# A change to a kernel

A Trainium2 kernel in raw Bass. Each change is traced through the code before it is run; then its result is given, and at the end why.

## The inputs

From the reference program:

~~~python
D_MODEL = 1024
BATCH = 1
SEQ = 1024
DEPTH = 1
DEC_BATCH = 1
DEC_SEQ = 32
PAST_LEN = 512
CHUNK = 64
N_META = 16
Q_BLOCK = 128
META_PAD = Q_BLOCK - N_META
RET_HEADS = 4
RET_QK_DIM = D_MODEL // 8
RET_V_DIM = D_MODEL // 4
RET_QK_W = RET_HEADS * RET_QK_DIM
RET_V_W = RET_HEADS * RET_V_DIM
FOX_HEADS = 8
FOX_DIM = D_MODEL // 8
FOX_W = FOX_HEADS * FOX_DIM
D_FF = 4 * D_MODEL
ROPE_BASE = 10000.0
EPS = 1e-6
NEG_INF = -1e30
IN_SIZES = (RET_QK_W, RET_QK_W, RET_V_W, RET_V_W, FOX_W, FOX_W, FOX_W, FOX_HEADS, D_MODEL, D_MODEL)
IN_W = 2 * RET_QK_W + 2 * RET_V_W + 3 * FOX_W + FOX_HEADS + 2 * D_MODEL
kernel_name = "hybrid_retention_fox_stream_step"
_drawn_inputs = setup_inputs
def setup_inputs(seed: int = 0) -> dict:
    key = jax.random.key(seed)
    ks = jax.random.split(key, 20)
    nrm = jax.random.normal
    x_prompt = nrm(ks[0], (BATCH, SEQ, D_MODEL), jnp.float32)
    x_sample = nrm(ks[1], (DEC_BATCH, DEC_SEQ, D_MODEL), jnp.float32)
    state_ret = 0.3 * nrm(ks[2], (DEPTH, DEC_BATCH, RET_HEADS, RET_QK_DIM, RET_V_DIM), jnp.float32)
    cache_fox_k = nrm(ks[3], (DEPTH, DEC_BATCH, PAST_LEN, FOX_HEADS, FOX_DIM), jnp.float32)
    cache_fox_v = nrm(ks[4], (DEPTH, DEC_BATCH, PAST_LEN, FOX_HEADS, FOX_DIM), jnp.float32)
    b_forget = jnp.linspace(1.0, 5.0, FOX_HEADS, dtype=jnp.float32)[None, :] + 0.1 * nrm(ks[5], (DEPTH, FOX_HEADS), jnp.float32)
    cache_fox_logf = jax.nn.log_sigmoid(
        b_forget[:, None, None, :] + 0.5 * nrm(ks[6], (DEPTH, DEC_BATCH, PAST_LEN, FOX_HEADS), jnp.float32))
    meta_tokens = nrm(ks[7], (N_META, D_MODEL), jnp.float32)
    norm1_g = 1.0 + 0.02 * nrm(ks[8], (DEPTH, D_MODEL), jnp.float32)
    w_in = nrm(ks[9], (DEPTH, D_MODEL, IN_W), jnp.float32) * D_MODEL ** -0.5
    q_norm_g = 1.0 + 0.02 * nrm(ks[10], (DEPTH, FOX_DIM), jnp.float32)
    k_norm_g = 1.0 + 0.02 * nrm(ks[11], (DEPTH, FOX_DIM), jnp.float32)
    ret_gn_g = 1.0 + 0.02 * nrm(ks[12], (DEPTH, RET_V_W), jnp.float32)
    w_ret_out = nrm(ks[13], (DEPTH, RET_V_W, D_MODEL), jnp.float32) * RET_V_W ** -0.5
    w_fox_out = nrm(ks[14], (DEPTH, FOX_W, D_MODEL), jnp.float32) * FOX_W ** -0.5
    w_o = nrm(ks[15], (DEPTH, D_MODEL, D_MODEL), jnp.float32) * D_MODEL ** -0.5
    norm2_g = 1.0 + 0.02 * nrm(ks[16], (DEPTH, D_MODEL), jnp.float32)
    w_ff1 = nrm(ks[17], (DEPTH, D_MODEL, D_FF), jnp.float32) * D_MODEL ** -0.5
    w_ff2 = nrm(ks[18], (DEPTH, D_FF, D_MODEL), jnp.float32) * D_FF ** -0.5
    return {"x_prompt": x_prompt, "x_sample": x_sample, "state_ret": state_ret,
            "cache_fox_k": cache_fox_k, "cache_fox_v": cache_fox_v, "cache_fox_logf": cache_fox_logf,
            "meta_tokens": meta_tokens, "norm1_g": norm1_g, "w_in": w_in, "b_forget": b_forget,
            "q_norm_g": q_norm_g, "k_norm_g": k_norm_g, "ret_gn_g": ret_gn_g,
            "w_ret_out": w_ret_out, "w_fox_out": w_fox_out, "w_o": w_o, "norm2_g": norm2_g,
            "w_ff1": w_ff1, "w_ff2": w_ff2}
def setup_inputs(seed=0):
    import zlib
    import numpy as np
    out = dict(_drawn_inputs(seed))
    spreads = {}
    factors = {'q_norm_g': 186.898, 'ret_gn_g': 22.17, 'norm2_g': 9.279}
    for name, (base, spread) in spreads.items():
        noise = np.random.default_rng([zlib.crc32(name.encode()), seed]).standard_normal(out[name].shape)
        drawn = base * np.exp(spread * noise) if base else spread * noise
        out[name] = __import__('jax').numpy.asarray(drawn.astype(out[name].dtype))
    for name, factor in factors.items():
        out[name] = (out[name] * factor).astype(out[name].dtype)
    return out
~~~

## The kernel

This version passes the check below. Parts that the changes do not touch are left out, as marked.

~~~python
from contextlib import ExitStack
import concourse.bass as bass
from concourse import mybir
F32 = mybir.dt.float32
F32R = mybir.dt.float32r
ALU = mybir.AluOpType
ACT = mybir.ActivationFunctionType
AX = mybir.AxisListType
P = 128
D = 1024
KC = D // P
SEQ = 1024
NT = SEQ // P
NS = 32
NM = 16
NPAST = 512
# ... lines 17 to 23 stand in the diff
RV = 256
EPS = 1e-6
SCALE = float(P) ** -0.5
NEG = -1e30
W_RQ, W_RV, W_RG, W_FQ, W_FK, W_FV, W_FF, W_GA, W_GB = 0, 1024, 2048, 3072, 4096, 5120, 6144, 6152, 7176
UNIT = 1024
NB = 2
MB = 6
def hybrid_step(nc, x_prompt, x_sample, state_ret, cache_k, cache_v, cache_logf, meta, norm1_g, w_in,
# ... lines 33 to 36 left out
    def sb(name, shape, dt=F32, stack=ctx):
        return stack.enter_context(nc.sbuf_tensor(name, shape, dt))
    def sem(name):
        return ctx.enter_context(nc.semaphore(name))
    def wait(eng, s, value):
        if not isinstance(value, int) or value > 0:
            eng.wait_ge(s, value)
# ... lines 44 to 49 left out
    win = w_in.rearrange("l (k p) n -> p (l k) n", p=P)
# ... lines 51 to 59 left out
    pk = p_k.rearrange("l b t h d -> (l b t) (h d)")
    pv = p_v.rearrange("l b t h d -> (l b t) (h d)")
    plf = p_logf.rearrange("l b t h -> (l b t) h")
    sk = s_k.rearrange("l b t h d -> (l b t) (h d)")
    sv = s_v.rearrange("l b t h d -> (l b t) (h d)")
    slf = s_logf.rearrange("l b t h -> (l b t) h")
    def dram(name, shape, dt=F32):
        return nc.dram_tensor(name, shape, dt, kind="Internal").ap()
    pq = dram("q_rows", (NM + SEQ, D))
    sq = dram("q_rows_sample", (NS, D))
    prv = dram("rv_rows", (NM + SEQ, D))
    srv = dram("rv_rows_sample", (NS, D))
    rot = dram("rotated", (8, P, TALL))
    gates = dram("gates", (3 * KC, P, TOUT))
# ... lines 74 to 87 stand in the diff
    mx = sb("neg_max", [P, 2])
    lsum = sb("row_sum", [P, 2])
    linv = sb("row_sum_inv", [P, 2])
    bfT = sb("b_forget_col", [FH, 1])
# ... lines 92 to 104 stand in the diff
        ("probs", [P, 2, SEQ + NM], F32), ("fqT", [P, TOUT], F32), ("probsT", [P, NT + 1, P], F32),
        ("fkcT", [P, NPAST], F32), ("rot_tmp", [P, 2, 2, 360], F32), ("fkT", [P, SEQ + NM + NS], F32),
        ("fq_rows", [P, NT, P], F32), ("few_rows", [P, P], F32), ("fk_rows", [P, NT, P], F32),
        ("fk_rows_c", [P, NC, P], F32),
        ("negc_rows", [P, SEQ + NM + NPAST + NS], F32), ("fv_rows", [P, NT, P], F32), ("fv_rows_m", [P, P], F32), ("fv_rows_s", [P, P], F32),
        ("fv_rows_c", [P, NC, P], F32),
        ("fox_stage", [P, TOUT], F32), ("ret_loads", [P, 3848], F32), ("negc_masked", [P, TOUT], F32)])
    (_, mT, state, sTd, kd, qg, rvrow, rvm, rvs, yraw, bns, rgT, _, s0s, rqT, rkT, dec) = arena([
        ("stage_kept", [P, 2, TALL], F32), ("merged_T", [P, KC, TOUT], F32), ("ret_state", [P, RV], F32),
        ("scores_T", [P, 2, P], F32), ("k_decayed", [P, 2, P], F32), ("q_decayed", [P, 2, P], F32),
        ("rv_rows_sb", [P, NT, RV], F32), ("rv_rows_m", [NM, RV], F32), ("rv_rows_s", [NS, RV], F32),
        ("y_raw", [P, NQ, RV], F32), ("bn_stats", [P, NQ, 8], F32), ("ret_gate_T", [P, 2, TOUT], F32),
        ("attention_end", [P, 312], F32), ("sample_state", [P, RV], F32), ("rqT", [P, TALL], F32),
        ("rkT", [P, TALL], F32), ("decay", [P, 264], F32)])
    _, _, _, araw0, _, araw1 = arena([
        ("stage_kept2", [P, 2, TALL], F32), ("merged_T_kept", [P, KC, TOUT], F32), ("ret_state_kept", [P, RV], F32),
        ("ret_out_back0", [P, 3, TOUT], F32), ("x_again_kept", [P, 5216], F32), ("ret_out_back1", [P, 3, TOUT], F32)])
    _, _, yT, xrow, ssq, mtmp = arena([
# ... lines 123 to 125 left out
    _, rt, _, hsq = arena([("to_roots", [P, 19040], F32), ("roots", [P, 6, 352], F32), ("sums_kept", [P, TOUT], F32),
                           ("h_squares", [P, 2, 352], F32)])
    _, yout = arena([("to_y_rows", [P, 19040], F32), ("y_rows", [P, 2, D], F32)])
# ... lines 129 to 131 left out
    pt = ctx.enter_context(nc.psum_tensor("ps_turn", [P, 2, 512], F32))
    with ExitStack() as narrow:
        pd = narrow.enter_context(nc.psum_tensor("ps_dense", [P, NB, 512], F32))
        ps = narrow.enter_context(nc.psum_tensor("ps_scores", [P, 3 * 512], F32))
        po = narrow.enter_context(nc.psum_tensor("ps_out", [P, 512], F32))
    pm = ctx.enter_context(nc.psum_tensor("ps_mlp", [P, MB, 512], F32))
# ... lines 138 to 143 stand in the diff
    pad_ok = sem("pad_zeroed")
    x_in = [sem(f"x_landed{i}") for i in range(NQ)]
    dch = sem("dve_chain")
    a_ssq = sem("ssq_ready")
    a_root = sem("root_ready")
# ... lines 149 to 151 left out
    a_hi = sem("act_hi_ready")
    a_lo = sem("act_lo_ready")
    T3 = [(0, 358), (358, 358), (716, 356)]
    O3 = [(0, 352), (352, 352), (704, 352)]
    class At:
        def __init__(self, first, step=0, i=None):
            self.first, self.step, self.i = first, step, i
        def __add__(self, k):
            return At(self.first + k, self.step, self.i)
        def __sub__(self, k):
            return self + (-k)
        def mod(self, m):
            assert self.i is None or self.step % m == 0
            return self.first % m
        def times(self, m, plus=0):
            return At(self.first * m + plus, self.step * m, self.i).v
# ... lines 168 to 177 stand in the diff
    U_WO, N_WO = U_RET + 8, N_RET + 24
    U_MLP, N_MLP = U_WO + 8, N_WO + 24
# ... lines 180 to 183 left out
    ST_STRIP = 48
    ST_TURN = ST_STRIP * STRIPS
    ST_GB = ST_TURN + 64 * FH
    ST_RET = ST_GB + 16 * 8
    def wide(n):
# ... lines 189 to 196 stand in the diff
        sp.dma_start(raw[:, u.mod(2), :].rearrange("p (k m) -> p k m", k=k), src).then_inc(w_in_s[u.mod(2)], 16)
# ... lines 198 to 213 stand in the diff
            lhs, rhs = ((b, hi), (a, lo), (a, hi))[x % 3]
            mm = nc.tensor.matmul(bank(n)[:, 0:w], lhs[:, k, m0:m0 + P], rhs[:, k, c:c + w],
                                  start=(x == 0), stop=(x == 3 * kc - 1))
        if part == parts - 1:
# ... lines 218 to 232 stand in the diff
        chain[0] = chain[0] + 1
        dve.wait_ge(dch, chain[0].v)
    def root_end(dve, w, scale, chain, c0=0):
        v, r, rr, e, t, o = (stat[:, x, c0:c0 + w] for x in (1, 2, 3, 4, 6, 5))
        link(dve, nc.vector.reciprocal(rr, r), chain)
        link(dve, nc.vector.tensor_tensor(e, rr, rr, ALU.mult), chain)
        link(dve, nc.vector.tensor_tensor(t, e, v, ALU.mult), chain)
        link(dve, nc.vector.tensor_scalar(e, t, -0.5, 1.5, ALU.mult, ALU.add), chain)
        link(dve, nc.vector.scalar_tensor_tensor(o, rr, scale, e, ALU.mult, ALU.mult), chain)
    def turn_rows_pe(pe, rows_ap, i, a_base, norm_base):
        pe.wait_ge(v_norm, norm_base + i + 1)
        for g in range(2):
            wait(pe, a_lo, a_base + max(2 * i + g - 1, 0))
            for c in range(4):
                mm = nc.tensor.transpose(pt[:, g, c * P:c * P + P],
# ... lines 248 to 253 left out
    def resplit_lo(dve, j, src, base):
        c, w = O3[j]
        for k in range(KC):
            dve.wait_ge(a_hi, base + KC * j + k + 1)
            nc.vector.tensor_tensor(xl[:, k, c:c + w], src[k][:, c:c + w], xh[:, k, c:c + w], ALU.subtract).then_inc(a_lo, 1)
        if j == 2:
            dve.wait_ge(a_lo, base + 3 * KC)
# ... lines 261 to 265 left out
    m_rows = [mT[:, k, :] for k in range(KC)]
# ... lines 267 to 281 stand in the diff
            out.append((-1, q, len(out) % 2))
# ... lines 283 to 301 left out
    NKEY = SEQ + NM
# ... lines 303 to 318 left out
    S_ROWS = slice(P - NS, P)
# ... lines 320 to 331 left out
    CH = [(TOUT, NM)] + [(i * P, P) for i in range(NT)] + [(SEQ, NS)]
# ... lines 333 to 336 left out
    RT_GROUPS.append((None, [(0, NT, P), (1, NT, P)]))
# ... lines 338 to 344 stand in the diff
    unit_v = sem("rotated_ready")
# ... lines 346 to 349 left out
    lf_st = sem("logf_stored")
# ... lines 351 to 353 left out
    s_read = sem("scores_read")
# ... lines 355 to 388 left out
    def _(sp):
        sp.dma_start(ident[:], c_ident).then_inc(const_in, 16)
        def load_xrows(i):
            sp.dma_start(xt[:, i, :], xp[i * P:(i + 1) * P, :]).then_inc(x_in[i], 16)
        for i in range(3):
            load_xrows(i)
        sp.dma_start(g1[:], norm1_g[0].partition_broadcast(P)).then_inc(const_in, 16)
        sp.dma_start(maskf[:], c_mask).then_inc(const_in, 16)
# ... lines 397 to 425 stand in the diff
                             (krow[:], pk[NM:, hc].rearrange("(i p) d -> p i d", p=P)), (mix[64:64 + NM, :], pk[0:NM, hc]),
                             (mix[32:32 + NS, :], sk[:, hc]), (kcrow[:], ck[:, hc].rearrange("(i p) d -> p i d", p=P))):
                sp.dma_start(dst, src).then_inc(ld_qk, 16)
        def load_v(h):
            hc = bass.ds(h.times(P), P)
            for dst, src in ((vrow[:], pv[NM:, hc].rearrange("(i p) d -> p i d", p=P)), (vmrow[0:NM, :], pv[0:NM, hc]),
                             (vsrow[0:NS, :], sv[:, hc]), (vcrow[:], cv[:, hc].rearrange("(i p) d -> p i d", p=P))):
                sp.dma_start(dst, src).then_inc(ld_v, 16)
            row = negc[bass.ds(h.v, 1), :].rearrange("a n -> (a n)")
            sp.dma_start(ncr[:], row.partition_broadcast(P)).then_inc(ld_n, 16)
# ... lines 436 to 448 stand in the diff
            turn_unit(h + 1, 0)
# ... lines 450 to 558 left out
        sp.wait_ge(lf_st, 64)
        sp.wait_ge(stored, ST_RET)
# ... lines 561 to 596 stand in the diff
            for b in range(2):
                h = At(b, 2, i)
                pool.wait_ge(unit_v, h.times(1, 1))
                pool.dma_start(row_of(rot, h), stage[:, b, :]).then_inc(stored, 16)
                pool.wait_ge(stored, h.times(64, ST_TURN + 16))
                pool.wait_ge(bank_free, h.times(9, N_TURN + 6))
                pool.dma_start(row_of(gates, h, 3, 0), stage[:, 1 - b, 0:TOUT]).then_inc(stored, 16)
                pool.wait_ge(stored, h.times(64, ST_TURN + 32))
                pool.wait_ge(o_read, h.times(9, O0 + 9))
                pool.dma_start(row_of(foxT, h), fst[:]).then_inc(stored, 16)
                pool.wait_ge(stored, h.times(64, ST_TURN + 48))
# ... lines 608 to 632 left out
        for half in range(2):
            with pool.Fori(0, 2) as i:
                ret_head(At(2 * half, 1, i), half == 0)
    @block.tensor
    def _(pe):
# ... lines 638 to 656 stand in the diff
                mm = nc.tensor.transpose(pt[0:FH, 0, c * P:c * P + P], crow[:, c, :], ident[:])
            mm.then_inc(t_done[0], 1)
            pe.wait_ge(lf_ok, 1)
            for i in range(NQ):
# ... lines 661 to 673 stand in the diff
            pe.wait_ge(t_read[bank], h.times(PER_BANK[bank], T_READ0[bank] + nth(g)))
            if j < 0:
                for src, c, n in turn_prologue(blocks)[0]:
                    mm = nc.tensor.transpose(pt[:, bank, c:c + n], src, ident[0:n, 0:n])
            else:
                for x, b in enumerate(blocks):
                    p = prob[:, j % 2, prob_col(j, b):prob_col(j, b) + P]
                    if j == NT:
                        mm = nc.tensor.matmul(pt[:, bank, x * NS:x * NS + NS], p, ident[:, S_ROWS], start=True, stop=True)
                    else:
                        mm = nc.tensor.transpose(pt[:, bank, x * P:x * P + P], p, ident[:])
# ... lines 685 to 874 left out
        def turn_y(i):
# ... lines 876 to 879 left out
            for g in range(2):
                wait(pe, (y_rd, y_ra)[g], i)
                for c in range(4):
                    mm = nc.tensor.transpose(pt[:, g, c * P:c * P + P], yT[:, 4 * g + c, t], ident[:])
# ... lines 884 to 899 left out
    def _(act):
        def square1(i):
            act.wait_ge(x_in[i], 16 if i < NT else 32)
            wait(act, a_ssq, i - 1)
            nc.scalar.activation(xsq[:, i % 2, :], xt[:, i, :], ACT.Square, accum_out=stat[:, 0, i:i + 1]).then_inc(a_ssq, 1)
# ... lines 905 to 933 stand in the diff
            act.wait_ge(e_done, 1)
            nc.scalar.activation(lfc[:, 1, :], lfc[:, 0, :], ACT.Ln, bias=1.0).then_inc(lf_e, 1)
        def logf_rows():
# ... lines 937 to 970 stand in the diff
            nc.scalar.activation(prob[m, j % 2, 0:n], prob[m, j % 2, 0:n], ACT.Exp, bias=mx[m, j % 2:j % 2 + 1],
                                 accum_out=lsum[m, j % 2:j % 2 + 1]).then_inc(e_done, 1)
        def reads(h, gs):
            for g in gs:
                if GROUPS[g][2] == 1:
                    act.wait_ge(t_done[1], h.times(PER_BANK[1], T_ATT[1] + nth(g) + 1))
                    read_group(lambda o, i_: nc.scalar.copy(o, i_), g).then_inc(t_read[1], 1)
        def turn_split(h, x):
            split_hi(act, At(U_TURN + 3 * h.first + x, 3 * h.step, h.i),
                     At(N_TURN + 9 * h.first + 3 * x - 6, 9 * h.step, h.i))
        with act.Fori(0, FH // 2) as i:
            for b in range(2):
                h = At(b, 2, i)
                reads(h, range(6))
# ... lines 985 to 991 left out
        def open_gate(x, i=None, step=0):
            act.wait_ge(g_in[x % 2], At(16 * (x // 2 + 1), 8 * step, i).v)
# ... lines 994 to 1110 left out
    def _(dve):
        ch = [At(0)]
        dve.wait_ge(const_in, 48)
        def norm1_batch(b):
# ... lines 1115 to 1117 left out
            dve.wait_ge(a_root, b + 1)
            root_end(dve, 3, 1.0, ch, 3 * b)
        def norm_row(i, src, dst, gain, t_base):
# ... lines 1121 to 1123 left out
            nc.vector.scalar_tensor_tensor(dst[:, i % 2, :], src[:, i, :], stat[:, 5, i:i + 1], gain[:],
                                           ALU.mult, ALU.mult).then_inc(v_norm, 1)
        def forget_read(j):
            c, w = T3[j]
# ... lines 1128 to 1156 stand in the diff
            dve.wait_ge(small_in, 80)
            dve.wait_ge(lf_e, 1)
            link(dve, nc.vector.memset(lfc[:, 0, :], 1.0), ch)
            nc.vector.scalar_tensor_tensor(lf[:], lf[:], 0.0, lfc[:, 1, :], ALU.min, ALU.subtract).then_inc(lf_ok, 1)
# ... lines 1161 to 1163 left out
            nc.vector.tensor_copy(cst[:, NKEY:NKEY + NPAST], pt[0:FH, 0, :]).then_inc(t_read[0], 1)
            dve.wait_ge(t_read[0], 1)
            nc.vector.tensor_tensor_scan(cst[:, 0:NM], one[:, 0:NM], lf[:, TOUT:TALL], 0.0, ALU.mult, ALU.add).then_inc(o_read, 1)
            dve.wait_ge(o_read, 1)
# ... lines 1168 to 1199 stand in the diff
                dve.wait_ge(t_done[1], NQ + 1)
                dve.wait_ge(a_ssq, NQ)
# ... lines 1202 to 1218 stand in the diff
                dve.wait_ge(ld_n, h.times(16, 16))
                blocks = [P, NT, P]
                nc.vector.tensor_tensor(ncm[:, 0:SEQ].rearrange("p (b w) -> p b w", w=P),
                                        ncr[:, NM:NKEY].rearrange("p (b w) -> p b w", w=P),
# ... lines 1223 to 1251 left out
        def turn_read(h, t):
# ... lines 1253 to 1260 left out
            if x:
                nc.vector.tensor_copy(stage[:, slot, c:c + w], z).then_inc(bank_free, 1)
# ... lines 1263 to 1265 left out
            nc.vector.tensor_tensor(tmp[0:64, 1, 0:w], z[64:P], sinT[64:P, c:c + w], ALU.mult)
            nc.vector.tensor_tensor(tmp[64:P, 1, 0:w], z[0:64], sinT[0:64, c:c + w], ALU.mult).then_inc(bank_free, 1)
            dve.wait_ge(bank_free, (n + 1).v)
            ins = nc.vector.tensor_tensor(stage[:, slot, c:c + w], tmp[:, 0, 0:w], tmp[:, 1, 0:w], ALU.add)
            if j == 2:
                ins.then_inc(unit_v, 1)
        c0 = ch[0]
        with dve.Fori(0, FH // 2) as i:
            for b in range(2):
                h = At(b, 2, i)
                ch[0] = At(c0.first + 10 * b, 20, i)
                reads(h, range(3))
# ... lines 1278 to 1296 left out
        ch[0] = At(c0.first + 10 * FH)
# ... lines 1298 to 1331 left out
        def ret_head(r, fox):
# ... lines 1333 to 1361 left out
            ret_bd(r, NCH - 1)
# ... lines 1363 to 1369 stand in the diff
                m = P if i < NT else NS
                ins = nc.vector.tensor_scalar(yraw[0:m, i, :], yraw[0:m, i, :], bns[0:m, i, 6:7], stat[0:m, 5, i:i + 1],
                                              ALU.subtract, ALU.mult)
            ins.then_inc(r_n, 1)
# ... lines 1374 to 1376 left out
            for q, (e, tiles) in enumerate(RT_GROUPS):
                dve.wait_ge(r_t, r.times(5, q + 1))
                gain = lambda ee: gnT[:, bass.ds(r.times(2, ee), 1)]
                if e is not None:
                    t0 = tiles[0][1] * P
                    ins = nc.vector.scalar_tensor_tensor(rgT[:, e, t0:t0 + 512], pt[:, q % 2, :], gain(e),
                                                         rgT[:, e, t0:t0 + 512], ALU.mult, ALU.mult)
                else:
                    for ee in range(2):
                        ins = nc.vector.scalar_tensor_tensor(rgT[:, ee, SEQ:TOUT], pt[:, q % 2, P * ee:P * ee + NS],
# ... lines 1387 to 1543 left out
    cos, sin = np.cos(ang).astype(f).T, np.sin(ang).astype(f).T
    cosT = np.concatenate([cos, cos], 0)
    sinT = np.concatenate([sin, -sin], 0)
# ... lines 1547 to 1576 left out
~~~

## The check

Each version is built for the chip and then run in the instruction-level simulator with its race detector on. The run must end, and the outputs must be finite and agree with the reference within bounds. A version can fail by a data race, a semaphore race, a deadlock, NaN or inf, wrong values, a read of memory that it has not written, or a refusal by the build. The simulator fills memory that was never written with NaN and refuses most reads of bytes that still belong to an earlier tile.

## Change 1, to the kernel above

~~~diff
--- before.py
+++ after.py
@@ -17,7 +17,6 @@
 NC = NPAST // P
 TOUT = SEQ + NS
 TALL = TOUT + NM
-TPAD = (NT + 1) * P
 NQ = NT + 1
 FH = 8
 RH = 4
@@ -74,14 +73,14 @@
     negc = dram("neg_cumsum", (FH, SEQ + NM + NPAST + NS))
     foxT = dram("fox_out_T", (KC, P, TOUT))
     retT = dram("ret_out_T", (KC, P, TOUT))
-    xh = sb("act_hi", [P, KC, TPAD], F32R)
-    xl = sb("act_lo", [P, KC, TPAD], F32R)
+    xh = sb("act_hi", [P, KC, TALL], F32R)
+    xl = sb("act_lo", [P, KC, TALL], F32R)
     raw = sb("w_raw", [P, 2, UNIT])
     wh = sb("w_hi", [P, 4, UNIT], F32R)
     wl = sb("w_lo", [P, 4, UNIT], F32R)
     ident = sb("ident", [P, P])
     maskf = sb("mask", [P, P])
-    stat = sb("stat", [P, 8, 18])
+    stat = sb("stat", [P, 8, 36])
     gnT = sb("gn_gain", [P, KC])
     g2T = sb("norm2_gain", [P, KC])
     ones = sb("ones", [P, P])
@@ -92,13 +91,15 @@
     def arena(sizes):
         with ExitStack() as s:
             return [sb(n, shape, dt, s) for n, shape, dt in sizes]
-    xt, xn, g1, xsq = arena([("x_rows", [P, NQ, D], F32), ("xn_rows", [P, 2, D], F32), ("norm1_bc", [P, D], F32), ("x_squares", [P, 2, D], F32)])
-    lfc, cosT, sinT, gq, gk, cst, crow, lfr, ncum, _, junk, lf, _, rows = arena([
-        ("lf_tmp", [FH, 2, TALL], F32), ("cos", [P, TALL], F32), ("sin", [P, TALL], F32),
-        ("gq_bc", [P, P], F32), ("gk_bc", [P, P], F32), ("cumsum", [FH, TALL + NPAST], F32),
-        ("cache_lf_rows", [P, NC, FH], F32), ("logf_rows", [P, NQ, FH], F32),
-        ("neg_cumsum_sb", [FH, SEQ + NM + NPAST + NS], F32), ("norm1_end", [P, 6520], F32),
-        ("row_squares", [P, 18, P], F32), ("logf_T", [FH, TALL], F32), ("values_end", [P, 208], F32), ("strip_rows", [P, 2, NQ, 256], F32)])
+    xsq, xn, _, xt, g1 = arena([("x_squares", [P, 2, D], F32), ("xn_rows", [P, 2, D], F32), ("rows_even_first", [P, 7208], F32),
+                                ("x_rows", [P, NQ, D], F32), ("norm1_bc", [P, D], F32)])
+    wxh, _, cosT, sinT, rows0, wxl, gq, gk, crow, lfr, _, lfc, cst, junk, lf, _, rows1, xq = arena([
+        ("w_hi_more", [P, 2, UNIT], F32R), ("stage_end", [P, 96], F32), ("cos", [P, TALL], F32), ("sin", [P, TALL], F32),
+        ("rows_even", [P, NQ, 512], F32), ("w_lo_more", [P, 2, UNIT], F32R), ("gq_bc", [P, P], F32), ("gk_bc", [P, P], F32),
+        ("cache_lf_rows", [P, NC, FH], F32), ("logf_rows", [P, NQ, FH], F32), ("to_loads", [P, 296], F32),
+        ("lf_tmp", [FH, 2, TALL], F32), ("cumsum", [FH, SEQ + NM + NPAST + NS], F32), ("row_squares", [P, 2, 4, P], F32),
+        ("logf_T", [FH, TALL], F32), ("loads_end", [P, 240], F32), ("rows_odd", [P, NQ, 512], F32), ("x_last", [P, KC, P], F32R)])
+    rows = (rows0, rows1)
     (stage, _, _, prob, qT, pT, kcT, rtmp, kT, qrow, mix, krow, kcrow, ncr, vrow, vmrow, vsrow, vcrow,
      fst, _, ncm) = arena([
         ("stage", [P, 2, TALL], F32), ("cos_kept", [P, TALL], F32), ("sin_kept", [P, TALL], F32),
@@ -138,6 +139,7 @@
     w_in_s = [sem(f"w_landed{i}") for i in range(2)]
     w_hi_s = sem("w_hi_ready")
     w_lo_s = sem("w_lo_ready")
+    w_free = sem("strip_weights_used")
     mm_done = sem("dense_done")
     bank_free = sem("dense_read")
     const_in = sem("const_landed")
@@ -168,10 +170,10 @@
         @property
         def v(self):
             return self.first if self.i is None else self.i * self.step + self.first
-    STRIPS = 16
-    U_FF, N_FF = 2, NQ
+    STRIPS = 8
+    U_FF, N_FF = 4, NQ
     U_STRIP, N_STRIP = 1, 3
-    U_TURN, N_TURN = U_STRIP + 2 * STRIPS, N_STRIP + NQ * STRIPS
+    U_TURN, N_TURN = U_STRIP + 4 * STRIPS, N_STRIP + NQ * STRIPS
     U_GB, N_GB = U_TURN + 3 * FH, N_TURN + 9 * FH
     U_FOX, N_FOX = U_GB + 8, N_GB + 24
     U_RET, N_RET = U_FOX + 8, N_FOX + 24
@@ -189,8 +191,18 @@
         return n.first >= N_WO
     def bank(n):
         return pm[:, (n - N_WO + NB).mod(MB)] if wide(n) else pd[:, n.mod(NB)]
+    def strip_unit(s, j):
+        return At(U_STRIP + 4 * s + j if s else j)
+    def strip_n(s):
+        return N_STRIP + NQ * s if s else 0
     def ring(u):
-        return 1 + (u.first - U_TURN) % 3 if U_TURN <= u.first < U_GB else u.mod(4)
+        if u.first < U_TURN:
+            return (0, 2, 3, 1, 4, 5)[u.first % 6]
+        return 1 + (u.first - U_TURN) % 3 if u.first < U_GB else u.mod(4)
+    def slot_hi(x):
+        return wh[:, x, :] if x < 4 else wxh[:, x - 4, :]
+    def slot_lo(x):
+        return wl[:, x, :] if x < 4 else wxl[:, x - 4, :]
     def load_unit(sp, u, src):
         wait(sp, w_lo_s, (u - 1).v)
         k = src.shape[1]
@@ -198,16 +210,20 @@
     def split_hi(act, u, n):
         act.wait_ge(w_in_s[u.mod(2)], At(u.first // 2, u.step // 2, u.i).times(16, 16))
         wait(act, mm_done, n.v)
-        nc.scalar.copy(wh[:, ring(u), :], raw[:, u.mod(2), :]).then_inc(w_hi_s, 1)
+        nc.scalar.copy(slot_hi(ring(u)), raw[:, u.mod(2), :]).then_inc(w_hi_s, 1)
+    def split_hi_early(act, u, uses):
+        act.wait_ge(w_in_s[u.mod(2)], u.first // 2 * 16 + 16)
+        act.wait_ge(w_free, uses)
+        nc.scalar.copy(slot_hi(ring(u)), raw[:, u.mod(2), :]).then_inc(w_hi_s, 1)
     def split_lo(dve, u):
         dve.wait_ge(w_hi_s, (u + 1).v)
-        nc.vector.tensor_tensor(wl[:, ring(u), :], raw[:, u.mod(2), :], wh[:, ring(u), :],
+        nc.vector.tensor_tensor(slot_lo(ring(u)), raw[:, u.mod(2), :], slot_hi(ring(u)),
                                 ALU.subtract).then_inc(w_lo_s, 1)
     def turned_piece(pe, n, us, c, w, part, hi=xh, lo=xl, kc=KC, m0=0, parts=3):
         if part == 0:
             wait(pe, bank_free, (n - ((MB if wide(n) else NB) - 1)).v)
         width = UNIT // kc
-        a, b = (x[:, us, :].rearrange("p (k m) -> p k m", m=width) for x in (wh, wl))
+        a, b = (x.rearrange("p (k m) -> p k m", m=width) for x in (slot_hi(us), slot_lo(us)))
         each = 3 * kc // parts
         for x in range(part * each, (part + 1) * each):
             k = x // 3
@@ -218,15 +234,21 @@
             mm.then_inc(mm_done, 1)
     def turned_step(pe, n, us, c, w, **kw):
         turned_piece(pe, n, us, c, w, 0, parts=1, **kw)
-    def strip_step(pe, n, u, i):
-        wait(pe, bank_free, (n - 1).v)
+    def strip_step(pe, s, i):
+        n = At(strip_n(s) + i)
+        wait(pe, bank_free, n.first - 1)
+        out = pd[:, n.mod(NB), :]
         for k in range(KC):
-            us = (u + k // 4).mod(4)
-            a, b = (x[:, us, 256 * (k % 4):256 * (k % 4) + 256] for x in (wh, wl))
+            u = strip_unit(s, k // 2)
+            if i == 0 and k % 2 == 0:
+                pe.wait_ge(w_lo_s, u.first + 1)
+            a, b = (x(ring(u))[:, 512 * (k % 2):512 * (k % 2) + 512] for x in (slot_hi, slot_lo))
             t = slice(i * P, i * P + P)
-            for q, (lhs, rhs) in enumerate(((xh, b), (xl, a), (xh, a))):
-                mm = nc.tensor.matmul(pd[:, n.mod(NB), 0:256], lhs[:, k, t], rhs,
-                                      start=(k == 0 and q == 0), stop=(k == KC - 1 and q == 2))
+            pairs = ((xq[:, k, :], b), (xq[:, k, :], a)) if i == NT else ((xh[:, k, t], b), (xl[:, k, t], a), (xh[:, k, t], a))
+            for q, (lhs, rhs) in enumerate(pairs):
+                mm = nc.tensor.matmul(out, lhs, rhs, start=(k == 0 and q == 0), stop=(k == KC - 1 and q == len(pairs) - 1))
+            if i == NT and k in (1, 3, 5):
+                mm.then_inc(w_free, 1)
         mm.then_inc(mm_done, 1)
     def link(dve, ins, chain):
         ins.then_inc(dch, 1)
@@ -267,15 +289,26 @@
     ret_rows = [(araw0, araw1)[k // 3][:, k % 3, :] for k in range(6)] + [rgT[:, e, :] for e in range(2)]
     def act_cols(x, i, g):
         return x[:, 4 * g:4 * g + 4, i * P:i * P + P]
+    LAST = NS + NM
     def turn_rows_act(act, i, t_base):
         for g in range(2):
             act.wait_ge(t_done[g], t_base[g] + i + 1)
-            nc.scalar.copy(act_cols(xh, i, g), pt[:, g, :].rearrange("p (c t) -> p c t", c=4)).then_inc(a_hi, 1)
+            z = pt[:, g, :].rearrange("p (c t) -> p c t", c=4)
+            if i < NT:
+                nc.scalar.copy(act_cols(xh, i, g), z).then_inc(a_hi, 1)
+                continue
+            nc.scalar.copy(xh[:, 4 * g:4 * g + 4, SEQ:], z[:, :, 0:LAST])
+            nc.scalar.copy(xq[:, 4 * g:4 * g + 4, 0:64], z[:, :, 0:64]).then_inc(a_hi, 1)
     def turn_rows_dve(dve, i, h_base):
         for g in range(2):
             dve.wait_ge(a_hi, h_base + 2 * i + g + 1)
-            nc.vector.tensor_tensor(act_cols(xl, i, g), pt[:, g, :].rearrange("p (c t) -> p c t", c=4),
-                                    act_cols(xh, i, g), ALU.subtract).then_inc(a_lo, 1)
+            z = pt[:, g, :].rearrange("p (c t) -> p c t", c=4)
+            if i < NT:
+                nc.vector.tensor_tensor(act_cols(xl, i, g), z, act_cols(xh, i, g), ALU.subtract).then_inc(a_lo, 1)
+                continue
+            ks = slice(4 * g, 4 * g + 4)
+            nc.vector.tensor_tensor(xl[:, ks, SEQ:], z[:, :, 0:LAST], xh[:, ks, SEQ:], ALU.subtract)
+            nc.vector.tensor_tensor(xq[:, ks, 64:P], z[:, :, 0:64], xq[:, ks, 0:64], ALU.subtract).then_inc(a_lo, 1)
     def att_groups():
         out = []
         for q in range(6):
@@ -338,7 +371,7 @@
     bf_in = sem("b_forget_landed")
     small_in = sem("small_landed")
     ms_ok = sem("mean_square_ready")
-    ssq2 = sem("strip_ssq")
+    sq_s = sem("strip_squares")
     ssq_v = sem("strip_mean_square")
     strip_ok = sem("strip_ready")
     stored = sem("stored")
@@ -397,29 +430,26 @@
         for i in range(3, 6):
             load_xrows(i)
         for j in range(2):
-            load_unit(sp, At(j), win[:, 4 * j:4 * j + 4, W_FQ:W_FQ + 256])
+            load_unit(sp, At(j), win[:, 2 * j:2 * j + 2, W_FQ:W_FQ + 512])
         for i in range(6, NT):
             load_xrows(i)
         sp.wait_ge(pad_ok, 1)
         sp.dma_start(xt[0:NS, NT, :], xs).then_inc(x_in[NT], 16)
         sp.dma_start(xt[NS:NS + NM, NT, :], meta).then_inc(x_in[NT], 16)
         cols = [W_FQ, W_FK, W_FV, W_RV]
-        def strip_units(u, c):
-            for j in range(2):
-                load_unit(sp, u + j, win[:, 4 * j:4 * j + 4, c])
+        def strip_units(s, js=range(4)):
+            c = cols[s // 2] + 512 * (s % 2)
+            for j in js:
+                load_unit(sp, strip_unit(s, j), win[:, 2 * j:2 * j + 2, c:c + 512])
+        strip_units(0, (2, 3))
         load_unit(sp, At(U_FF), win[:, :, W_FF:W_FF + P])
         sp.dma_start(bfT[:], b_forget.rearrange("a h -> h a")).then_inc(bf_in, 16)
-        strip_units(At(U_STRIP + 2), slice(W_FQ + 256, W_FQ + 512))
         sp.wait_ge(a_lo, A_NORM1)
         for dst, src in ((crow[:], clf.rearrange("(c p) h -> p c h", p=P)), (gq[:], q_norm_g[0].partition_broadcast(P)),
                          (gk[:], k_norm_g[0].partition_broadcast(P)), (cosT[:], c_cos), (sinT[:], c_sin)):
             sp.dma_start(dst, src).then_inc(small_in, 16)
-        for s in range(2, 4):
-            strip_units(At(U_STRIP + 2 * s), slice(W_FQ + 256 * s, W_FQ + 256 * s + 256))
-        for kind in range(1, 4):
-            with sp.Fori(0, 2) as i:
-                for s in range(2):
-                    strip_units(At(U_STRIP + 8 * kind + 2 * s, 4, i), bass.ds(i * 512 + (cols[kind] + 256 * s), 256))
+        for s in range(1, STRIPS):
+            strip_units(s)
         def load_qk(h):
             hc = bass.ds(h.times(P), P)
             for dst, src in ((qrow[:], pq[NM:, hc].rearrange("(i p) d -> p i d", p=P)), (mix[0:NS, :], sq[:, hc]),
@@ -436,13 +466,13 @@
         def turn_unit(h, q):
             load_unit(sp, At(U_TURN + 3 * h.first + q, 3 * h.step, h.i),
                       win[:, :, bass.ds(h.times(P, (W_RQ, W_RG, W_GA)[q]), P)])
-        sp.wait_ge(stored, 8 * ST_STRIP)
+        sp.wait_ge(stored, 4 * ST_STRIP)
         sp.wait_ge(lf_st, 64)
         sp.wait_ge(few_ok, 1)
         load_qk(At(0))
         turn_unit(At(0), 0)
         turn_unit(At(0), 1)
-        sp.wait_ge(stored, 12 * ST_STRIP)
+        sp.wait_ge(stored, 6 * ST_STRIP)
         load_v(At(0))
         turn_unit(At(0), 2)
         def next_head(h):
@@ -561,36 +591,33 @@
         sp.wait_ge(r_sto, RH * 64)
     @block.gpsimd
     def _(pool):
+        nc.gpsimd.memset(stat[:, 0, :], 1.0)
         nc.gpsimd.memset(xt[:, NT, :], 0.0).then_inc(pad_ok, 1)
         nc.gpsimd.memset(ones[:], 1.0).then_inc(ones_ok, 1)
-        def store_strip(s, prompt, sample, c, normed, n=None):
+        def store_strip(s, prompt, sample, normed):
+            c = slice(512 * (s % 2), 512 * (s % 2) + 512)
             if normed:
-                pool.wait_ge(strip_ok, (s + 1).v)
+                pool.wait_ge(strip_ok, s + 1)
             else:
-                pool.wait_ge(bank_free, (n + NQ).v)
-            src = rows[:, s.mod(2)]
+                pool.wait_ge(bank_free, strip_n(s) + NQ)
+            src = rows[s % 2]
             pool.dma_start(prompt[NM:, c].rearrange("(i p) d -> p i d", p=P), src[:, 0:NT, :]).then_inc(stored, 16)
-            pool.wait_ge(stored, s.times(ST_STRIP, 16))
+            pool.wait_ge(stored, ST_STRIP * s + 16)
             pool.dma_start(sample[:, c], src[0:NS, NT, :]).then_inc(stored, 16)
-            pool.dma_start(prompt[0:NM, c], src[NS:NS + NM, NT, :]).then_inc(stored, 16)
-            pool.wait_ge(stored, s.times(ST_STRIP, ST_STRIP))
+            pool.dma_start(prompt[0:NM, c], src[NS:LAST, NT, :]).then_inc(stored, 16)
+            pool.wait_ge(stored, ST_STRIP * s + ST_STRIP)
         def store_logf():
             pool.wait_ge(s_read, 1)
-            pool.dma_start(negc, ncum[:]).then_inc(lf_st, 16)
+            pool.dma_start(negc, cst[:]).then_inc(lf_st, 16)
             pool.wait_ge(lf_r, 1)
             pool.dma_start(plf[NM:, :].rearrange("(i p) h -> p i h", p=P), lfr[:, 0:NT, :]).then_inc(lf_st, 16)
             pool.dma_start(slf, lfr[0:NS, NT, :]).then_inc(lf_st, 16)
             pool.dma_start(plf[0:NM, :], lfr[NS:NS + NM, NT, :]).then_inc(lf_st, 16)
             pool.wait_ge(lf_st, 64)
-        for s in range(4):
-            store_strip(At(s), pq, sq, slice(256 * s, 256 * s + 256), True)
+        for s in range(STRIPS):
+            store_strip(s, *((pq, sq), (pk, sk), (pv, sv), (prv, srv))[s // 2], s < 4)
             if s == 0:
                 store_logf()
-        for kind, (p_rows, s_rows) in ((1, (pk, sk)), (2, (pv, sv)), (3, (prv, srv))):
-            with pool.Fori(0, 2) as i:
-                for s in range(2):
-                    store_strip(At(4 * kind + s, 2, i), p_rows, s_rows, bass.ds(i * 512 + 256 * s, 256), kind == 1,
-                                At(N_STRIP + NQ * (4 * kind + s), 2 * NQ, i))
         def row_of(x, h, m=1, k=0):
             return x[bass.ds(h.times(m, k), 1)].rearrange("a p n -> (a p) n")
         with pool.Fori(0, FH // 2) as i:
@@ -638,19 +665,14 @@
         pe.wait_ge(const_in, 48)
         for i in range(4):
             turn_rows_pe(pe, xn, i, 0, 0)
-        pe.wait_ge(w_lo_s, 2)
         for i in range(NQ):
             if i + 4 < NQ:
                 turn_rows_pe(pe, xn, i + 4, 0, 0)
             pe.wait_ge(a_lo, 2 * i + 2)
-            strip_step(pe, At(i), At(0), i)
+            strip_step(pe, 0, i)
         pe.wait_ge(w_lo_s, U_FF + 1)
         for j, (c, w) in enumerate(T3):
-            turned_step(pe, At(N_FF + j), U_FF % 4, c, w)
-        def strip(u, n):
-            pe.wait_ge(w_lo_s, (u + 2).v)
-            for i in range(NQ):
-                strip_step(pe, n + i, u, i)
+            turned_step(pe, At(N_FF + j), ring(At(U_FF)), c, w)
         def logf_turns():
             pe.wait_ge(small_in, 80)
             for c in range(NC):
@@ -661,13 +683,11 @@
                 w = P if i < NT else NS + NM
                 mm = nc.tensor.transpose(pt[0:w, 1, FH * i:FH * i + FH], lf[:, i * P:i * P + w], ident[0:FH, 0:FH])
             mm.then_inc(t_done[1], 1)
-        for s in range(1, 4):
-            strip(At(U_STRIP + 2 * s), At(N_STRIP + NQ * s))
+        for s in range(1, STRIPS):
+            for i in range(NQ):
+                strip_step(pe, s, i)
             if s == 1:
                 logf_turns()
-        for kind in range(1, 4):
-            for s in range(4):
-                strip(At(U_STRIP + 8 * kind + 2 * s), At(N_STRIP + NQ * (4 * kind + s)))
         T_READ0 = (1, 1)
         def tgroup(h, g):
             j, blocks, bank = GROUPS[g]
@@ -905,29 +925,45 @@
         def root1(b):
             act.wait_ge(ms_ok, b + 1)
             nc.scalar.activation(stat[:, 2, 3 * b:3 * b + 3], stat[:, 1, 3 * b:3 * b + 3], ACT.Sqrt).then_inc(a_root, 1)
+        def head_squares(s, tiles):
+            for i in tiles:
+                m = P if i < NT else LAST
+                act.wait_ge(bank_free, strip_n(s) + i + 1)
+                wait(act, sq_s, NQ * s + i - 1)
+                for e in range(4):
+                    ins = nc.scalar.activation(junk[0:m, i % 2, e, :], rows[s % 2][0:m, i, e * P:e * P + P], ACT.Square,
+                                               accum_out=stat[0:m, 0, 4 * i + e:4 * i + e + 1])
+                ins.then_inc(sq_s, 1)
+        act.wait_ge(pad_ok, 1)
         for i in range(3):
             square1(i)
         root1(0)
         square1(3)
         turn_rows_act(act, 0, (0, 0))
+        for j in range(2):
+            split_hi(act, At(j), At(0))
         square1(4)
         turn_rows_act(act, 1, (0, 0))
         square1(5)
+        split_hi(act, At(2), At(0))
         root1(1)
-        square1(6)
         turn_rows_act(act, 2, (0, 0))
-        split_hi(act, At(0), At(0))
-        split_hi(act, At(1), At(0))
-        square1(7)
+        split_hi(act, At(3), At(0))
         turn_rows_act(act, 3, (0, 0))
-        square1(8)
-        turn_rows_act(act, 4, (0, 0))
+        for i in range(6, NQ):
+            square1(i)
         root1(2)
-        for i in range(5, NQ):
+        for i in range(4, NQ):
             turn_rows_act(act, i, (0, 0))
+        act.wait_ge(a_ssq, NQ)
         split_hi(act, At(U_FF), At(0))
-        split_hi(act, At(U_STRIP + 2), At(0))
-        split_hi(act, At(U_STRIP + 3), At(N_FF))
+        head_squares(0, range(0, 4))
+        split_hi(act, strip_unit(1, 0), At(0))
+        head_squares(0, range(4, NT))
+        for j in (1, 2):
+            split_hi_early(act, strip_unit(1, j), j)
+        split_hi(act, strip_unit(1, 3), At(NQ))
+        head_squares(0, range(NT, NQ))
         def log_gates():
             act.wait_ge(lf_raw, 1)
             nc.scalar.activation(lfc[:, 0, :], lfc[:, 1, :], ACT.Exp, scale=-1.0).then_inc(e_done, 1)
@@ -937,34 +973,30 @@
             act.wait_ge(t_done[1], NQ + 1)
             nc.scalar.copy(lfr[:, 0:NT, :], pt[:, 1, 0:NT * FH].rearrange("p (i h) -> p i h", h=FH)).then_inc(t_read[1], 1)
             nc.scalar.copy(lfr[0:NS + NM, NT, :], pt[0:NS + NM, 1, NT * FH:NQ * FH]).then_inc(lf_r, 1)
-        def strip(s, root, squares):
-            u, n = At(U_STRIP + 2 * s.first, 2 * s.step, s.i), At(N_STRIP + NQ * s.first, NQ * s.step, s.i)
-            for j in range(2):
-                split_hi(act, u + 2 + j, n)
-            if root:
-                act.wait_ge(ssq_v, s.v)
+        def strip(s):
+            squares = s < 4
+            if s + 1 < STRIPS:
+                for j in range(2):
+                    split_hi(act, strip_unit(s + 1, j), At(strip_n(s)))
+            else:
+                split_hi(act, At(U_TURN), At(strip_n(s)))
+            if s <= 4:
+                act.wait_ge(ssq_v, s)
                 nc.scalar.activation(stat[:, 2, :], stat[:, 1, :], ACT.Sqrt).then_inc(a_root, 1)
             if squares:
-                head_squares(s, n)
-        def head_squares(s, n):
-            for i in range(NQ):
-                act.wait_ge(bank_free, (n + i + 1).v)
-                for e in range(2):
-                    ins = nc.scalar.activation(junk[:, 2 * i + e, :], rows[:, s.mod(2), i, e * P:e * P + P], ACT.Square,
-                                               accum_out=stat[:, 0, 2 * i + e:2 * i + e + 1])
-            ins.then_inc(ssq2, 1)
-        head_squares(At(0), At(0))
+                head_squares(s, range(0, NT - 1))
+            if s + 1 < STRIPS:
+                for j in (2, 3):
+                    split_hi_early(act, strip_unit(s + 1, j), 3 * s + j - 1)
+            else:
+                split_hi_early(act, At(U_TURN + 1), 3 * s + 3)
+            if squares:
+                head_squares(s, range(NT - 1, NQ))
         log_gates()
-        strip(At(1), True, True)
+        strip(1)
         logf_rows()
-        with act.Fori(0, 3) as i:
-            for s in range(2):
-                strip(At(2 + s, 2, i), True, True)
-        strip(At(8), True, False)
-        strip(At(9), False, False)
-        with act.Fori(0, 3) as i:
-            for s in range(2):
-                strip(At(10 + s, 2, i), False, False)
+        for s in range(2, STRIPS):
+            strip(s)
         def exps(h, j):
             act.wait_ge(m_done, h.times(9, j + 1))
             m, n = att_shape(j)
@@ -1128,29 +1160,42 @@
             dve.wait_ge(bf_in, 16)
             dve.wait_ge(mm_done, N_FF + j + 1)
             nc.vector.tensor_scalar(lf[:, c:c + w], pd[0:FH, (N_FF + j) % NB, 0:w], bfT[:, 0:1], None, ALU.add).then_inc(bank_free, 1)
-        def strip_read(s, n, i):
-            dve.wait_ge(mm_done, (n + i + 1).v)
-            nc.vector.tensor_copy(rows[:, s.mod(2), i, :], pd[:, (n + i).mod(NB), 0:256]).then_inc(bank_free, 1)
+        def strip_read(s, i):
+            n = strip_n(s) + i
+            dve.wait_ge(mm_done, n + 1)
+            z, r = pd[:, n % NB, :], rows[s % 2]
+            if i < NT:
+                nc.vector.tensor_copy(r[:, i, :], z).then_inc(bank_free, 1)
+                return
+            link(dve, nc.vector.tensor_copy(r[0:LAST, i, :], z[64:64 + LAST]), ch)
+            nc.vector.tensor_tensor(r[0:LAST, i, :], r[0:LAST, i, :], z[0:LAST], ALU.add).then_inc(bank_free, 1)
         for i in range(NQ):
             if i % 3 == 0:
                 norm1_batch(i // 3)
             norm_row(i, xt, xn, g1, (0, 0))
             if i:
                 turn_rows_dve(dve, i - 1, 0)
-            if i == 3:
+            if i == 1:
                 split_lo(dve, At(0))
                 split_lo(dve, At(1))
-            if i >= 5:
-                strip_read(At(0), At(0), i - 5)
+            if i in (2, 3):
+                split_lo(dve, At(i))
+            if i >= 6:
+                strip_read(0, i - 6)
         turn_rows_dve(dve, NQ - 1, 0)
-        for i in range(4, NQ):
-            strip_read(At(0), At(0), i)
-            if i in (6, 7):
-                split_lo(dve, At(i - 4))
-        forget_read(0)
-        split_lo(dve, At(U_STRIP + 3))
-        forget_read(1)
-        forget_read(2)
+        for i in range(3, NQ):
+            strip_read(0, i)
+            if i == 3:
+                dve.wait_ge(a_ssq, NQ)
+                split_lo(dve, At(U_FF))
+            if i == 4:
+                split_lo(dve, strip_unit(1, 0))
+            if i == 7:
+                for j in (1, 2):
+                    split_lo(dve, strip_unit(1, j))
+        split_lo(dve, strip_unit(1, 3))
+        for j in range(3):
+            forget_read(j)
         dve.wait_ge(bank_free, N_FF + 3)
         nc.vector.scalar_tensor_tensor(lfc[:, 1, :], lf[:], -1.0, lf[:], ALU.mult, ALU.max).then_inc(lf_raw, 1)
         def logf_rest():
@@ -1168,32 +1213,42 @@
             link(dve, nc.vector.tensor_tensor_scan(cst[:, NM:NKEY], one[:, 0:SEQ], lf[:, 0:SEQ], cst[:, NM - 1:NM], ALU.mult, ALU.add), ch)
             link(dve, nc.vector.tensor_tensor_scan(cst[:, NKEY:NKEY + NPAST], one[:, 0:NPAST], cst[:, NKEY:NKEY + NPAST], 0.0, ALU.mult, ALU.add), ch)
             link(dve, nc.vector.tensor_tensor_scan(cst[:, NKEY + NPAST:], one[:, 0:NS], lf[:, SEQ:TOUT], cst[:, NKEY + NPAST - 1:NKEY + NPAST], ALU.mult, ALU.add), ch)
-            nc.vector.tensor_scalar(ncum[:], cst[:], -1.0, None, ALU.mult).then_inc(s_read, 1)
-        def strip(s, gain=None, scale=None):
-            u, n = At(U_STRIP + 2 * s.first, 2 * s.step, s.i), At(N_STRIP + NQ * s.first, NQ * s.step, s.i)
+            nc.vector.tensor_scalar(cst[:], cst[:], -1.0, None, ALU.mult).then_inc(s_read, 1)
+        def strip(s):
+            gain, scale = ((gq, SCALE), (gk, 1.0))[s > 2] if s <= 4 else (None, None)
             for i in range(NQ):
-                if i == 0:
-                    wait(dve, stored, s.times(ST_STRIP, -ST_STRIP) if s.i is not None or s.first > 1 else 0)
-                strip_read(s, n, i)
-                if i in (4, 5):
-                    split_lo(dve, u + (i - 2))
+                if i == 0 and s > 1:
+                    dve.wait_ge(stored, ST_STRIP * (s - 1))
+                if i == NQ - 1:
+                    if s + 1 < STRIPS:
+                        for j in (2, 3):
+                            split_lo(dve, strip_unit(s + 1, j))
+                    else:
+                        split_lo(dve, At(U_TURN + 1))
+                strip_read(s, i)
+                if i in (5, 6):
+                    if s + 1 < STRIPS:
+                        split_lo(dve, strip_unit(s + 1, i - 5))
+                    elif i == 5:
+                        split_lo(dve, At(U_TURN))
                 if gain is None:
                     continue
                 if i == 0:
-                    dve.wait_ge(ssq2, s.v)
+                    dve.wait_ge(sq_s, NQ * s)
                     nc.vector.tensor_scalar(stat[:, 1, :], stat[:, 0, :], 1.0 / P, EPS, ALU.mult, ALU.add).then_inc(ssq_v, 1)
                 if i == 1:
-                    dve.wait_ge(a_root, (s + 3).v)
-                    root_end(dve, 18, scale, ch)
+                    dve.wait_ge(a_root, s + 3)
+                    root_end(dve, 36, scale, ch)
                 if 1 <= i <= 3:
                     for x in range(3 * i - 3, 3 * i):
-                        for e in range(2):
-                            r = rows[:, 1 - s.mod(2), x, e * P:e * P + P]
-                            ins = nc.vector.scalar_tensor_tensor(r, r, stat[:, 5, 2 * x + e:2 * x + e + 1], gain[:], ALU.mult, ALU.mult)
+                        m = P if x < NT else LAST
+                        for e in range(4):
+                            r = rows[1 - s % 2][0:m, x, e * P:e * P + P]
+                            ins = nc.vector.scalar_tensor_tensor(r, r, stat[0:m, 5, 4 * x + e:4 * x + e + 1], gain[0:m], ALU.mult, ALU.mult)
                 if i == 3:
                     ins.then_inc(strip_ok, 1)
-        for s in range(1, 5):
-            strip(At(s), gq, SCALE)
+        for s in range(1, STRIPS):
+            strip(s)
             if s == 1:
                 logf_rest()
             if s == 2:
@@ -1202,17 +1257,6 @@
                 for tile in (mix, vmrow, vsrow):
                     ins = nc.vector.memset(tile[:], 0.0)
                 ins.then_inc(few_ok, 1)
-        c0 = ch[0]
-        with dve.Fori(0, 2) as i:
-            ch[0] = At(c0.first, 10, i)
-            for s in range(2):
-                strip(At(5 + s, 2, i), gk, 1.0)
-            assert ch[0].first == c0.first + 10
-        ch[0] = At(c0.first + 20)
-        strip(At(9))
-        with dve.Fori(0, 3) as i:
-            for s in range(2):
-                strip(At(10 + s, 2, i))
         def maxes(h, j):
             m, n = att_shape(j)
             if j == 0:
@@ -1363,7 +1407,7 @@
             read(6)
             nc.vector.tensor_scalar(stat[:, 1, 0:NQ], bns[:, :, 7], 1.0, EPS, ALU.mult, ALU.add).then_inc(r_v, 1)
             split(4)
-            dve.wait_ge(a_root, r.times(1, 12))
+            dve.wait_ge(a_root, r.times(1, 8))
             root_end(dve, NQ, 1.0, ch)
             read(7)
             for i in range(NQ):
~~~

### Trace

1. Hunks in order.
- Constants: `TPAD` goes.
- Buffers: `xh`/`xl` narrow from 1152 to 1072 columns; `stat` grows to 36 columns. The arenas are relaid: `wxh`/`wxl` give two extra weight slots, `rows0`/`rows1` hold 512-wide strips, `xq` is new, and `ncum` is merged into `cst`.
- Semaphores: `w_free` is new and `ssq2` becomes `sq_s`.
- Numbering: `STRIPS` 8, `U_FF` 4, four units per strip, six-slot `ring`.
- `split_hi_early`, `slot_hi`/`slot_lo`, and `strip_step` with `xq` on the last tile.
- `turn_rows_act`/`turn_rows_dve`: special last tile.
- SP: load order and thresholds of 4 and 6 strips.
- Pool: `stat` memset and straight-line stores.
- PE: strip loops.
- ACT: norm1 order, `head_squares`, `strip`.
- DVE: `strip_read`, norm1 loop, `strip`; `a_root` offset 12 becomes 8.

2. Arena words. First arena: `xsq` 0–2048, `xn` 2048–4096, `xt` 11304–20520, `g1` 20520–21544. Second: `wxh` 0–2048, `cosT` 2144, `sinT` 3216–4288, `rows0` 4288–8896, `wxl` 8896–10944, `gq`, `gk`, `crow`, `lfr` up to 11304, `lfc` 11600–13744, `cst` 13744–15328, `junk` 15328–16352, `lf` 16352–17424, `rows1` 17664–22272, `xq` 22272–23296. Does `xq`, written during norm1, hit live rows? It begins past 21544, so no. Does slot 4 or 5 overwrite `xsq`? ACT executes `act.wait_ge(a_ssq, NQ)` before `split_hi(act, At(U_FF), At(0))`. Closed.

3. Weight slots: unit u replaces unit u-6. Strip 1 has units 5–8; unit 6 replaces unit 0 and waits `w_free` 1, unit 7 replaces unit 1 at `w_free` 2, unit 8 replaces unit 2 at `mm_done` 9. A middle strip, s=3, loads strip 4's units 17–20. Units 17 and 18 replace 11 and 12 (strip 2), covered by `strip_n(3)`; 19 and 20 replace 13 and 14, freed at counts 10 and 11, and `3 * s + j - 1` gives 10 and 11. At the end, unit 33 uses slot 1, last held by unit 27 of strip 6; unit 34 uses slot 2, held by unit 31, freed at 24 = `3 * 7 + 3`. These counts agree.

4. Last tile: `xq` holds hi in columns 0–63 and lo in 64–127, both written. Product rows 64–111 are copied to SBUF through `link`, then added to `z[0:LAST]`. That add takes one PSUM tensor input; the Trainium skill's PSUM page allows VectorE at most one. Legal.

5. `stat`: columns 32–35, partitions 48–127, are never written by the squares. `nc.gpsimd.memset(stat[:, 0, :], 1.0)` supplies 1.0, and ACT waits `pad_ok` from the following Pool memset; each core finishes its share of the first before the second. `a_root` makes 3 norm1 counts plus 4 strip counts, so the first retention root is count 8, matching `r.times(1, 8)`.

6. The norm1 order on two in-order queues. The Trainium skill's PSUM page calls the ScalarE and VectorE queues strict FIFO, so a blocked wait blocks what follows it. ACT now runs: squares 0–2, `root1(0)`, square 3, turn 0, splits 0 and 1, square 4, turn 1, square 5, split 2, `root1(1)`, turn 2, split 3, turn 3, squares 6–8, `root1(2)`, then `for i in range(4, NQ): turn_rows_act(act, i, (0, 0))`. Can DVE keep pace with each item?
- DVE i=0: `norm1_batch(0)` answers `root1(0)`; `norm_row` 0.
- i=1: `norm_row` 1, `turn_rows_dve` 0 needs `a_hi` 2, given by turn 0; `split_lo` 0 and 1 follow the two ACT splits.
- i=2: `turn_rows_dve` 1 needs `a_hi` 4; split 2 comes before `root1(1)` on ACT, so `split_lo` 2 passes.
- i=3: `norm1_batch(1)` comes first and lets `root1(1)` through; `turn_rows_dve` 2 needs `a_hi` 6, and split 3 follows turn 2.
- i=4: `norm_row` 4, `turn_rows_dve` 3 needs `a_hi` 8, given by turn 3.

7. Trip i=5: `5 % 3` is 2, so no batch. `norm_row` 5, then `turn_rows_dve(dve, 4, 0)`, whose first line is `dve.wait_ge(a_hi, h_base + 2 * i + g + 1)` = 9. Turns 0–3 give exactly 8 increments. The ninth comes from `turn_rows_act(act, 4, ...)`, which now stands behind `root1(2)`. That begins `act.wait_ge(ms_ok, b + 1)` = 3.

8. Who raises `ms_ok` to 3? The body of `norm1_batch` is partly unprinted, but its calls are printed: `if i % 3 == 0: norm1_batch(i // 3)`, so batch 2 runs at i=6, behind the blocked wait of i=5. Batches 0 and 1 serve `root1(0)` and `root1(1)`. Could one batch raise it twice? Nothing printed suggests it; thresholds 1, 2, 3 match one count per batch, and `a_root` is waited at `b + 1` likewise. In the removed order, `turn_rows_act(act, 4, (0, 0))` stood before `root1(2)`, giving `a_hi` 10 in time. The cycle is ACT waiting for `ms_ok` 3 and DVE waiting for `a_hi` 9.

9. Can PE or SP break it? Neither increments those counts. PE stalls too: tile 4's strip product needs `a_lo` 10, which DVE cannot supply.

10. A later place: `rows0` also overlaps `prob`, `qT` and `pT`, while strip 6's store reads it. The printed waits before head 0's reads reach only `6 * ST_STRIP`. A missing order is possible there, but that point lies far past norm1.

11. Forecast: the slot, `xq` and `stat` changes hold where printed. The possible late race is not reached, because the ACT and DVE queues block each other at norm1's third batch on every schedule. The run is expected to stop in a deadlock.

Verdict before the run: it deadlocks (chance of passing: 3 in 100).

### Result

The version deadlocked.

~~~text
DeadlockException: Deadlock detected!
simulate(): machine quiescent with 60 timeline(s) still parked — deadlock:
  core 0 I-14449: parked on SemWait { wait: SyncWait { sync_type: semaphore, id: 130, ant_name: Some("mean_square_ready"), wait_mode: sem_ge_imm, wait_value: Some(3), wait_reg: None }, receive_overhead_ns: 8 }
[cut]
~~~

## Trying a fix

Steps 7 and 8 found it: I-14449's wait on `mean_square_ready` for 3 is `root1(2)`; the message is cut after it. Turn 4 must stand ahead of `root1(2)`. Step 10's missing order is mended too: ACT and DVE wait for `ST_TURN` before head 0.

~~~diff
--- before.py
+++ after.py
@@ -953,6 +953,7 @@
         for i in range(6, NQ):
             square1(i)
+        turn_rows_act(act, 4, (0, 0))
         root1(2)
-        for i in range(4, NQ):
+        for i in range(5, NQ):
             turn_rows_act(act, i, (0, 0))
         act.wait_ge(a_ssq, NQ)
@@ -1011,4 +1012,5 @@
             split_hi(act, At(U_TURN + 3 * h.first + x, 3 * h.step, h.i),
                      At(N_TURN + 9 * h.first + 3 * x - 6, 9 * h.step, h.i))
+        act.wait_ge(stored, ST_TURN)
         with act.Fori(0, FH // 2) as i:
             for b in range(2):
@@ -1315,4 +1317,5 @@
                 ins.then_inc(unit_v, 1)
         c0 = ch[0]
+        dve.wait_ge(stored, ST_TURN)
         with dve.Fori(0, FH // 2) as i:
             for b in range(2):
~~~

Turn 4 supplies `a_hi` 9 and 10, so DVE reaches batch 2 and raises `ms_ok` to 3; later turns follow as PE gets `a_lo`. The new `stored` waits order all strip stores before head 0 writes `qT`, `prob` and `fst`; Pool needs only strip 7's reads, so no cycle arises. Later arena overlaps that rest on left-out lines remain the main risk, since the first run never reached them. Chance of passing: 75 in 100.

The patched version passed the check.

The run confirms that turn 4 ahead of `root1(2)` removes the cycle; the patched version was not run on a chip. The `stored` waits, untested alone, guess at left-out lines: for `rows0`, 48 * 7 = 336 suffices, and `ST_TURN` (384) also holds all of head 0's ACT and DVE work back until strip 7's stores are done. `fst`, words 17664–18720, lies over `rows1`, which those stores read, but that calls for the order only before `fst` is first written. "Pool needs only strip 7's reads" is false: each store also follows Pool's earlier stores, and those wait for `strip_ok`, `s_read` and `lf_r` too. ACT and DVE raise these counts ahead of their new waits, so there is still no cycle.

## Why change 1 failed

The deciding rule is the code's wait counts together with the Trainium skill's PSUM page, which calls the ScalarE and VectorE queues strict FIFO: an increment queued behind a wait on the same engine cannot help to satisfy it. Before the change, tile 4's turn came early enough on ACT to carry DVE to its third batch. A chip would hang on the same waits (not run).

The trace in hindsight. The forecast and its cause were right; steps 6 to 8 decided it. One slip, in step 9: "PE stalls too: tile 4's strip product needs `a_lo` 10". PE stops earlier, at loop trip i=1, where `turn_rows_pe` for tile 5 waits `a_lo` at 2 * 5 + 0 - 1 = 9 and only 8 exist. The conclusion stands.

Step 8 inferred one `ms_ok` increment per batch from a partly unprinted body; the message fits it. Step 10's late race was not reached in the failing version. By the printed waits it is likely real, though part of the code between is left out: DVE's last strip wait reaches 48 * 6 = 288, and strip 6's store ends at 336. In the patched version the ACT and DVE waits of 384 cover that store.

To carry over. When a change reorders one in-order engine's work in a software pipeline, step the queues that exchange counts with it together and, at each wait, check that the engine that raises the count does not first need, directly or through a third engine, something now queued behind that wait.
